# Depthwise-convolution taps for one of the four channel tiles moved from VectorE to GpSimd during attention

A Trainium2 kernel in raw Bass, reviewed for correctness before it was run.

## The reference

~~~python
import jax, jax.numpy as jnp
from jax import lax
import numpy as np
D_MODEL = 1024
BATCH = 1
SEQ = 512
DEPTH = 2
CHUNK = 64
Q_BLOCK = 128
MLA_HEADS = 8
MLA_NOPE = 64
MLA_ROPE = 32
MLA_V = 64
Q_LORA = 384
KV_LORA = 256
ROPE_THETA = 10000.0
FOX_HEADS = 8
FOX_HEAD_DIM = 64
CONV_CHANNELS = 512
CONV_WIDTH = 31
FFN_HIDDEN = -(-8 * D_MODEL // (3 * 256)) * 256
N_BRANCHES = 3
RMS_EPS = 1e-6
LN_EPS = 1e-5
IN_SIZES = (
    Q_LORA,
    KV_LORA,
    MLA_ROPE,
    FOX_HEADS * FOX_HEAD_DIM,
    FOX_HEADS * FOX_HEAD_DIM,
    FOX_HEADS * FOX_HEAD_DIM,
    FOX_HEADS,
    2 * CONV_CHANNELS,
    N_BRANCHES * D_MODEL,
)
IN_WIDTH = int(sum(IN_SIZES))
IN_SPLITS = [int(v) for v in np.cumsum(IN_SIZES)[:-1]]
kernel_name = "hybrid_mla_fox_conformer_gated"
def rmsnorm(x, g):
    xf = x.astype(jnp.float32)
    y = xf * lax.rsqrt(jnp.mean(xf * xf, axis=-1, keepdims=True) + RMS_EPS)
    return (y * g.astype(jnp.float32)).astype(x.dtype)
def layernorm(x, g, b):
    xf = x.astype(jnp.float32)
    mu = jnp.mean(xf, axis=-1, keepdims=True)
    var = jnp.mean(jnp.square(xf - mu), axis=-1, keepdims=True)
    y = (xf - mu) * lax.rsqrt(var + LN_EPS)
    return (y * g.astype(jnp.float32) + b.astype(jnp.float32)).astype(x.dtype)
def apply_rope(x, cos, sin):
    half = x.shape[-1] // 2
    x1 = x[..., :half].astype(jnp.float32)
    x2 = x[..., half:].astype(jnp.float32)
    return jnp.concatenate([x1 * cos - x2 * sin, x2 * cos + x1 * sin], axis=-1).astype(x.dtype)
def block_attention(q, k, v, scale, diag_mask, cum=None):
    S = q.shape[2]
    outs = []
    for q0 in range(0, S, Q_BLOCK):
        q1 = q0 + Q_BLOCK
        s = jnp.einsum('bhqd,bhkd->bhqk', q[:, :, q0:q1], k[:, :, :q1]).astype(jnp.float32) * scale
        if cum is not None:
            s = s + cum[:, :, q0:q1, None] - cum[:, :, None, :q1]
        mask = jnp.concatenate([jnp.ones((Q_BLOCK, q0), dtype=bool), diag_mask], axis=1)
        s = jnp.where(mask, s, -jnp.inf)
        p = jax.nn.softmax(s, axis=-1).astype(v.dtype)
        outs.append(jnp.einsum('bhqk,bhkd->bhqd', p, v[:, :, :q1]))
    return jnp.concatenate(outs, axis=2)
def causal_depthwise_conv(u, w, b):
    y = lax.conv_general_dilated(
        u, w[:, None, :], window_strides=(1,), padding=[(CONV_WIDTH - 1, 0)],
        dimension_numbers=('NWC', 'WIO', 'NWC'), feature_group_count=u.shape[-1])
    return y + b
def setup_inputs(seed: int = 0) -> dict:
    key = jax.random.key(seed)
    ks = jax.random.split(key, 24)
    f32 = jnp.float32
    L = DEPTH
    def nrm(k, shape, fan_in, scale=1.0):
        return jax.random.normal(k, shape, f32) * (scale * fan_in ** -0.5)
    def gain(k, shape):
        return 1.0 + 0.05 * jax.random.normal(k, shape, f32)
    out_scale = (2.0 * DEPTH) ** -0.5
    x = jax.random.normal(ks[0], (BATCH, SEQ, D_MODEL), f32)
    positions = (jax.random.randint(ks[1], (BATCH, 1), 0, 4096, dtype=jnp.int32)
                 + jnp.arange(SEQ, dtype=jnp.int32)[None, :])
    b_forget = (jnp.linspace(1.0, 6.0, FOX_HEADS, dtype=f32)[None, :]
                + 0.1 * jax.random.normal(ks[10], (L, FOX_HEADS), f32))
    return {
        "x": x,
        "positions": positions,
        "norm_mix_g": gain(ks[2], (L, D_MODEL)),
        "w_in": nrm(ks[3], (L, D_MODEL, IN_WIDTH), D_MODEL),
        "b_gate": 0.01 * jax.random.normal(ks[4], (L, N_BRANCHES * D_MODEL), f32),
        "q_norm_g": gain(ks[5], (L, Q_LORA)),
        "w_uq": nrm(ks[6], (L, Q_LORA, MLA_HEADS * (MLA_NOPE + MLA_ROPE)), Q_LORA),
        "kv_norm_g": gain(ks[7], (L, KV_LORA)),
        "w_ukv": nrm(ks[8], (L, KV_LORA, MLA_HEADS * (MLA_NOPE + MLA_V)), KV_LORA),
        "b_forget": b_forget,
        "dw_kernel": nrm(ks[11], (L, CONV_WIDTH, CONV_CHANNELS), CONV_WIDTH),
        "dw_bias": 0.01 * jax.random.normal(ks[12], (L, CONV_CHANNELS), f32),
        "conv_ln_g": gain(ks[13], (L, CONV_CHANNELS)),
        "conv_ln_b": 0.01 * jax.random.normal(ks[14], (L, CONV_CHANNELS), f32),
        "w_bo_a": nrm(ks[15], (L, MLA_HEADS * MLA_V, D_MODEL), MLA_HEADS * MLA_V),
        "w_bo_b": nrm(ks[16], (L, FOX_HEADS * FOX_HEAD_DIM, D_MODEL), FOX_HEADS * FOX_HEAD_DIM),
        "w_bo_c": nrm(ks[17], (L, CONV_CHANNELS, D_MODEL), CONV_CHANNELS),
        "w_out": nrm(ks[18], (L, D_MODEL, D_MODEL), D_MODEL, out_scale),
        "norm_ffn_g": gain(ks[19], (L, D_MODEL)),
        "w_ffn_gate": nrm(ks[20], (L, D_MODEL, FFN_HIDDEN), D_MODEL),
        "w_ffn_up": nrm(ks[21], (L, D_MODEL, FFN_HIDDEN), D_MODEL),
        "w_ffn_down": nrm(ks[22], (L, FFN_HIDDEN, D_MODEL), FFN_HIDDEN, out_scale),
        "final_norm_g": gain(ks[23], (D_MODEL,)),
    }
def reference(x, positions, norm_mix_g, w_in, b_gate, q_norm_g, w_uq, kv_norm_g, w_ukv,
              b_forget, dw_kernel, dw_bias, conv_ln_g, conv_ln_b, w_bo_a, w_bo_b, w_bo_c,
              w_out, norm_ffn_g, w_ffn_gate, w_ffn_up, w_ffn_down, final_norm_g):
    B, S, _ = x.shape
    inv_freq = 1.0 / (ROPE_THETA ** (jnp.arange(0, MLA_ROPE, 2, dtype=jnp.float32) / MLA_ROPE))
    ang = positions.astype(jnp.float32)[..., None] * inv_freq
    cos, sin = jnp.cos(ang), jnp.sin(ang)
    idx = jnp.arange(Q_BLOCK)
    chunk_mask = (idx[:, None] // CHUNK) >= (idx[None, :] // CHUNK)
    frame_mask = idx[:, None] >= idx[None, :]
    mla_scale = (MLA_NOPE + MLA_ROPE) ** -0.5
    fox_scale = FOX_HEAD_DIM ** -0.5
    for l in range(DEPTH):
        h = rmsnorm(x, norm_mix_g[l])
        proj = jnp.einsum('bsd,dn->bsn', h, w_in[l])
        (c_q, c_kv, k_r, q_b, k_b, v_b, f_logit, conv_in, gate_logit) = jnp.split(proj, IN_SPLITS, axis=-1)
        q_a = (rmsnorm(c_q, q_norm_g[l]) @ w_uq[l]).reshape(B, S, MLA_HEADS, MLA_NOPE + MLA_ROPE)
        q_rope = apply_rope(q_a[..., MLA_NOPE:], cos[:, :, None, :], sin[:, :, None, :])
        kv = (rmsnorm(c_kv, kv_norm_g[l]) @ w_ukv[l]).reshape(B, S, MLA_HEADS, MLA_NOPE + MLA_V)
        k_rope = apply_rope(k_r, cos, sin)
        k_rope = jnp.broadcast_to(k_rope[:, :, None, :], (B, S, MLA_HEADS, MLA_ROPE))
        qa = jnp.concatenate([q_a[..., :MLA_NOPE], q_rope], axis=-1).transpose(0, 2, 1, 3)
        ka = jnp.concatenate([kv[..., :MLA_NOPE], k_rope], axis=-1).transpose(0, 2, 1, 3)
        va = kv[..., MLA_NOPE:].transpose(0, 2, 1, 3)
        o_a = block_attention(qa, ka, va, mla_scale, chunk_mask)
        o_a = o_a.transpose(0, 2, 1, 3).reshape(B, S, MLA_HEADS * MLA_V) @ w_bo_a[l]
        log_f = jax.nn.log_sigmoid(f_logit.astype(jnp.float32) + b_forget[l].astype(jnp.float32))
        cum = jnp.cumsum(log_f, axis=1).transpose(0, 2, 1)
        qf = q_b.reshape(B, S, FOX_HEADS, FOX_HEAD_DIM).transpose(0, 2, 1, 3)
        kf = k_b.reshape(B, S, FOX_HEADS, FOX_HEAD_DIM).transpose(0, 2, 1, 3)
        vf = v_b.reshape(B, S, FOX_HEADS, FOX_HEAD_DIM).transpose(0, 2, 1, 3)
        o_b = block_attention(qf, kf, vf, fox_scale, frame_mask, cum)
        o_b = o_b.transpose(0, 2, 1, 3).reshape(B, S, FOX_HEADS * FOX_HEAD_DIM) @ w_bo_b[l]
        u = conv_in[..., :CONV_CHANNELS] * jax.nn.sigmoid(conv_in[..., CONV_CHANNELS:])
        u = causal_depthwise_conv(u, dw_kernel[l], dw_bias[l])
        u = jax.nn.silu(layernorm(u, conv_ln_g[l], conv_ln_b[l]))
        o_c = u @ w_bo_c[l]
        g = jax.nn.sigmoid(gate_logit + b_gate[l])
        g_a, g_b, g_c = jnp.split(g, N_BRANCHES, axis=-1)
        y = g_a * o_a + g_b * o_b + g_c * o_c
        x = x + y @ w_out[l]
        h = rmsnorm(x, norm_ffn_g[l])
        ff = jax.nn.silu(h @ w_ffn_gate[l]) * (h @ w_ffn_up[l])
        x = x + ff @ w_ffn_down[l]
    return rmsnorm(x, final_norm_g)
_drawn_inputs = setup_inputs
def setup_inputs(seed=0):
    import zlib
    import numpy as np
    out = dict(_drawn_inputs(seed))
    spreads = {}
    factors = {'norm_mix_g': 3.176,
     'b_gate': 8.0,
     'q_norm_g': 8.0,
     'kv_norm_g': 8.0,
     'dw_bias': 8.0,
     'conv_ln_g': 3.938,
     'conv_ln_b': 8.0}
    for name, (base, spread) in spreads.items():
        noise = np.random.default_rng([zlib.crc32(name.encode()), seed]).standard_normal(out[name].shape)
        drawn = base * np.exp(spread * noise) if base else spread * noise
        out[name] = __import__('jax').numpy.asarray(drawn.astype(out[name].dtype))
    for name, factor in factors.items():
        out[name] = (out[name] * factor).astype(out[name].dtype)
    return out
~~~

## The kernel before

This version passed the check below.

Parts that the change does not touch are left out, as marked.

~~~python
from contextlib import ExitStack, contextmanager
import numpy as np
import concourse.bass as bass
from concourse import mybir
F32 = mybir.dt.float32
F32R = mybir.dt.float32r
BF16 = mybir.dt.bfloat16
I32 = mybir.dt.int32
ALU = mybir.AluOpType
ACT = mybir.ActivationFunctionType
AX_X = mybir.AxisListType.X
P = 128
DEPTH, D, T = 2, 1024, 512
DT = D // P
TT = T // P
Q_LORA, KV_LORA = 384, 256
NOPE, ROPE, VDIM, HEADS = 64, 32, 64, 8
PAIRS = HEADS // 2
CONV, TAPS = 512, 31
CT = CONV // P
FFN = 2816
FT = FFN // P
THETA = 10000.0
RMS_EPS, LN_EPS = 1e-6, 1e-5
MLA_SCALE = (NOPE + ROPE) ** -0.5
FOX_SCALE = NOPE ** -0.5
CHUNK_MASK = 64
MASKED = -1e30
C_Q = 0
C_KV = C_Q + Q_LORA
C_KR = C_KV + KV_LORA
C_QB = C_KR + ROPE
C_KB = C_QB + HEADS * NOPE
C_VB = C_KB + HEADS * NOPE
C_F = C_VB + HEADS * NOPE
C_CONV = C_F + HEADS
C_GATE = C_CONV + 2 * CONV
IN_WIDTH = C_GATE + 3 * D
PARAMS = (("norm_mix_g", 8), ("norm_ffn_g", 8), ("b_gate", 24), ("q_norm_g", 3), ("kv_norm_g", 2), ("dw_bias", 4),
          ("conv_ln_g", 4), ("conv_ln_b", 4))
R_MIX, R_FFN, R_BG, R_Q, R_KV, R_DWB, R_LNG, R_LNB = (sum(n for _, n in PARAMS[:i]) for i in range(8))
ROWS = sum(n for _, n in PARAMS)
G_ROWS = [DEPTH * sum(n for _, n in PARAMS[:i]) + (DT if i else 0) for i in range(8)]
PARAM_ROWS = DEPTH * ROWS + DT
MISC = 2 * ROPE + HEADS
CONV_CH, LAT_CH, UP_CH, QKV_CH, MERGE_CH, OUT_CH, FFN_CH, DOWN_CH = 8, 8, 8, 12, 48, 8, 44, 24
CHUNKS = CONV_CH + LAT_CH + UP_CH + QKV_CH + MERGE_CH + OUT_CH + FFN_CH + DOWN_CH
TILES = 8 + 6 + 14 + 12 + 48 + 8 + 44 + 8
EVENTS = 8 + 8 + 14 + 12 + 48 + 8 + 44 + 24
EVACS = TILES - 8
BANKS = 4
STEPS = 2 * HEADS * TT
RAW, SPLIT = 4, 2
DOWN_K = (8, 8, 6)
RAW_CREDIT, EVAC_CREDIT, EXP_CREDIT, TURN_CREDIT, O_CREDIT, STD_CREDIT = RAW, BANKS, BANKS, 2, 1, 1
CONV_TAPS = (0, 0, 1, 1, 2, 2, 3, 3)
UP_TAPS = (1, 1, 0, 0, 0, 0, 1, 1)
LN_TURNS = 3
PASS2_TURNS = D // P // 2
SWISH = ((), (0, 1), (2,), (3,))
FEED = ("v0", "q0", "k0", "v1", "q1", "k1", "v2", "q2", "k2", "v3", "q3", "k3", "g0", "g1", "g2", "g3", "g4", "g5")
FEED_STEPS = (4, 3, 3, 4, 3, 4, 3, 4, 3, 3, 4, 3, 4, 3, 4, 3, 4, 3)
FEED_END = [sum(FEED_STEPS[:n + 1]) - 1 for n in range(len(FEED))]
FEED_UNITS = [u for n in FEED_STEPS for u in {3: (3, 3, 2), 4: (2, 2, 2, 2)}[n]] + [3, 3]
GATES_AHEAD = 3
CUM_LOADS = {8: 0, 10: 1, 13: 2, 15: 3}
V_TURN_STEPS = {12: 0, 20: 1, 28: 2, 36: 3}
PASS1 = [(3, c) for c in range(4)] + [(j, c) for j in range(GATES_AHEAD) for c in (2, 3)] + [(j, c) for j in range(4, 8) for c in range(4)]
PASS1_TAPS = [3, 3, 2, 2] + [1] * 6 + [3, 3, 2, 2]
STEP_TAPS = [1 + (g % 3 == 1) if g < 62 else 0 for g in range(64)]
TAP_LIST = [(0, k) for k in range(sum(CONV_TAPS) + sum(UP_TAPS))]
TAP_LIST += [(c, k) for k in range(TAPS) for c in (1, 2, 3, 0) if (c, k) not in TAP_LIST]
STEP_TAPS[61] += CT * TAPS - sum(CONV_TAPS) - sum(UP_TAPS) - sum(PASS1_TAPS) - sum(STEP_TAPS)
assert min(STEP_TAPS) >= 0 and sum(FEED_UNITS) == 8 * len(FEED) + 6 and FEED_END[-1] == 61
P_AT = (0, P, 3 * P, 6 * P)
P_T_STEP = 3 * P
P_T_SIZE = 3 * P_T_STEP + T
CHUNK_LIST = (
    [(1024, None, 1, 1)] * 2 + [(512, None, 1, 1)] * 2 + [(1024, None, 1, 1)] * 2 + [(0, "misc", 1, 2)] * 2
    + [(1024, None, 1, 1)] * 8
    + [(768, None, 2, 3)] * 2 + [(384, None, 1, 3)] * 2 + [(512, None, 2, 2)] * 4
    + [(1024, None, 1, 1)] * 12
    + [(1024, None, 1, 1)] * (2 * GATES_AHEAD) + [(1024 if c < 2 else 512, None, 1, 1) for _, c in PASS1]
    + [(1024, None, 1, 1), (512, None, 1, 1)] * 8
    + [(1024, None, 1, 1)] * 8
    + [(1024, None, 1, 1)] * 44
    + [(P * k, None, 1, 1) for k in DOWN_K] * 8
)
assert len(CHUNK_LIST) == CHUNKS and sum(c[2] for c in CHUNK_LIST) == EVENTS
RING_COUNTS = [16 * sum(c[3] for c in CHUNK_LIST[i::RAW]) for i in range(RAW)]
SQUARES, FEEDS = 5 + CT + 2 * DT, 5 + CT + DT + DT + FT + DT
LAT_AT = {2: (0, 1), 3: (2,), 4: (3, 4)}
LAST = (len(PASS1) + 16 + 8 + FFN // P * 2 + 8) % BANKS
UP_TILES = (2, 2, 1, 1, 2, 2, 2, 2)
HALVES = [(i + ROPE // 2) % ROPE for i in range(ROPE)]
LAT, CONVS, UP, QKV, MERGE, MERGE2, OUT, FF, DOWN = 0, 8, 16, 24, 36, 68, 84, 92, 136
OWN = 1 + 1 + 4 + 2 + STEPS + DT + 1 + FT
TWO_PI = 2 * np.pi
ROUND = 1.5 * 2.0 ** 23
PI_PARTS = (6.28125, 4058 / 2.0 ** 21, 3.0199160e-7)
PI_DOWN = 3.1415925
def split_views(kind, size, to, of):
    H = ROPE // 2
# ... lines 104 to 121 left out
def repeat(eng, times, per):
    with eng.Fori(0, times) as i:
# ... lines 124 to 130 left out
        for (c, by), (_, n, dyn) in zip(per, old):
            c.n, c.dyn = n + by * times, dyn
def layers(per):
    for l in range(DEPTH):
        old = [c.n for c, _ in per]
# ... lines 136 to 138 left out
def trunk(nc, dram, out):
    KB = 1024
# ... lines 141 to 235 left out
    with ExitStack() as ctx:
        bank = [ctx.enter_context(nc.psum_tensor(f"bank{i}", [P, 512], F32)) for i in range(8)]
        s_bank, t_bank, o_bank, stat_bank = bank[0:4], bank[4:6], bank[6], bank[7]
        def sem(name):
            return ctx.enter_context(nc.semaphore(name))
# ... lines 241 to 269 left out
        vt_done = sem("vt_done")
        v_ready = sem("v_ready")
        ones_put = sem("ones_put")
        mask_zero = sem("mask_zero")
        mask_put = sem("mask_put")
        score_done = sem("score_done")
        max_ready = sem("max_ready")
        exp_done = sem("exp_done")
        norm_done = sem("norm_done")
        turn_done = sem("turn_done")
        turn_out = sem("turn_out")
        pv_done = sem("pv_done")
        o_hi_done = sem("o_hi_done")
        o_lo_done = sem("o_lo_done")
        tap_done = sem("tap_done")
        centred = sem("centred")
        conv_pre = sem("conv_pre")
        conv_out = sem("conv_out")
        y_ready = sem("y_ready")
        ff_ready = sem("ff_ready")
        out_tile = sem("out_tile")
        out_turned = sem("out_turned")
        out_scaled = sem("out_scaled")
        out_copied = sem("out_copied")
        put_done = sem("put_done")
        in_x = sem("in_x")
        in_par = sem("in_par")
        in_dw = sem("in_dw")
        in_const = sem("in_const")
        in_pos = sem("in_pos")
        in_bf = sem("in_bf")
# ... lines 301 to 312 left out
        def _(sp):
# ... lines 314 to 325 left out
            def keys(l, pair):
                sp.wait_ge(cum_ready, l + 1)
                sp.wait_ge(score_done, l * STEPS + 8 * (pair + 1))
                sp.dma_start(k_t[NOPE:NOPE + 1, 2 * pair:2 * pair + 2, :],
                             f_sum[2 * ROPE + 2 * pair:2 * ROPE + 2 * pair + 2, :]).then_inc(cum_put[pair], 16)
# ... lines 331 to 391 left out
                        block_of(w_gate, row, DT, i * (2 * P) + e * P)
                        block_of(w_up, row, DT, i * (2 * P) + e * P)
                for i in range(2):
                    for e in range(4):
                        for b in range(3):
                            block_of(w_down, l * FFN + 8 * b * P, DOWN_K[b], i * (4 * P) + e * P)
            for t in range(TT):
                sp.wait_ge(out_scaled, t + 1)
                sp.wait_ge(out_copied, TT + t + 1)
                sp.dma_start(out[t * P:(t + 1) * P, :], out_rows[:, t, :]).then_inc(put_done, 16)
            sp.wait_ge(put_done, TT * 16)
        @block.gpsimd
        def _(pool):
            sq, zero, stat = Count(), Count(), Count()
            score, pv, evac, fed, ohi, ol = Count(), Count(), Count(EVAC_CREDIT), Count(DT), Count(O_CREDIT), Count(O_CREDIT)
            own, fz, rt, op = Count(), Count(), Count(), Count()
            def clear(acc):
                nc.gpsimd.memset(acc[:], 0.0).then_inc(acc_zero, 1)
                pool.wait_ge(acc_zero, zero.add())
            def add_square(acc, ring, i):
                pool.wait_ge(sq_ready, sq.add())
                nc.gpsimd.tensor_tensor(acc[:], acc[:], ring[i % 2][:], ALU.add).then_inc(sq_added, 1)
                pool.wait_ge(sq_added, sq.value)
            def pair_low(pair):
                hi_out, lo_out = (oa_hi, ob_hi)[pair // PAIRS], (oa_lo, ob_lo)[pair // PAIRS]
                pool.wait_ge(o_hi_done, ohi.add())
                nc.gpsimd.tensor_tensor(lo_out[:, pair % PAIRS, :], o_raw[:], hi_out[:, pair % PAIRS, :].bitcast(F32),
                                        ALU.subtract).then_inc(o_lo_done, 1)
                pool.wait_ge(o_lo_done, ol.add())
                passed(pool)
            for s, credit in ((lo_done, RAW_CREDIT), (evac_done, EVAC_CREDIT), (exp_done, EXP_CREDIT),
                              (turn_out, TURN_CREDIT), (o_hi_done, O_CREDIT), (o_lo_done, O_CREDIT), (std_ready, STD_CREDIT)):
                pool.sem_inc(s, credit)
            nc.gpsimd.memset(ones[:], 1.0).then_inc(zero_ok, 1)
            nc.gpsimd.memset(eps_t[:, 0:1], RMS_EPS).then_inc(zero_ok, 1)
            nc.gpsimd.memset(eps_t[:, 1:2], LN_EPS).then_inc(zero_ok, 1)
            nc.gpsimd.memset(eps_t[:, 2:3], RMS_EPS / MLA_SCALE ** 2).then_inc(zero_ok, 1)
            nc.gpsimd.memset(u_pad[:, :, 0:TAPS - 1], 0.0).then_inc(zero_ok, 1)
            clear(x_acc)
            for j in range(DT):
                add_square(x_acc, x_sq, j)
            for l in layers([(sq, SQUARES), (zero, 5), (stat, 6), (score, STEPS), (pv, HEADS),
                                      (evac, EVACS), (fed, FEEDS), (ohi, HEADS), (ol, HEADS), (own, 2), (fz, 1), (rt, 2), (op, PAIRS)]):
                pool.wait_ge(stat_done, stat.add())
                passed(pool)
                clear(lat_acc)
                for j in range(3):
                    add_square(lat_acc, lat_sq, j)
                pool.wait_ge(stat_done, stat.add())
                passed(pool)
                clear(lat_acc)
                for j in range(2):
                    add_square(lat_acc, lat_sq, j + 1)
                stat.add()
                F = slice(2 * ROPE, MISC)
                pool.wait_ge(evac_done, evac.add(6))
                passed(pool)
                nc.gpsimd.tensor_scalar(key_a[F, :], misc_t[F, :], b_l[F, :], 0.0, ALU.add, ALU.min).then_inc(forget_m, 1)
                nc.gpsimd.tensor_scalar(misc_t[F, :], misc_t[F, :], b_l[F, :], None, ALU.add).then_inc(pool_own, 1)
                pool.wait_ge(forget_m, fz.add())
                passed(pool)
                nc.gpsimd.tensor_scalar(f_sum[F, :], key_a[F, :], 2.0, None, ALU.mult).then_inc(pool_own, 1)
                pool.wait_ge(pool_own, own.add(2))
                nc.gpsimd.tensor_tensor(f_sum[F, :], f_sum[F, :], misc_t[F, :], ALU.subtract).then_inc(forget_z, 1)
                pool.wait_ge(forget_z, fz.value)
                M = slice(NOPE + ROPE, NOPE + ROPE + TT)
                nc.gpsimd.memset(q_t[M, :, :], 0.0).then_inc(mask_zero, 1)
                nc.gpsimd.memset(k_t[M, :, :], 0.0).then_inc(mask_zero, 1)
                pool.wait_ge(mask_zero, 2 * (l + 1))
                half = ones[M, 0:CHUNK_MASK].unsqueeze(1).broadcast_to([TT, HEADS, CHUNK_MASK])
                for b in range(TT):
                    mine = ident[M, NOPE + ROPE + b:NOPE + ROPE + b + 1]
                    first, second = b * P, b * P + CHUNK_MASK
                    nc.gpsimd.tensor_scalar(q_t[M, :, first:first + CHUNK_MASK], half, mine, None, ALU.mult).then_inc(mask_put, 1)
                    nc.gpsimd.tensor_scalar(k_t[M, :, second:second + CHUNK_MASK], half, mine, MASKED, ALU.mult, ALU.mult).then_inc(mask_put, 1)
                evac.add(CONV_CH + 2)
                for g in range(HEADS):
                    if g % 4 == 0:
                        pool.wait_ge(rope_turned, rt.add())
                    rows = slice(ROPE * (g % 4), ROPE * (g % 4 + 1))
                    nc.gpsimd.tensor_tensor(q_t[NOPE:NOPE + ROPE, g, :], rope_t[rows, g // 4 * 2, :],
                                            rope_t[rows, g // 4 * 2 + 1, :], ALU.add).then_inc(rope_put, 1)
                evac.add(12)
                for pair in range(2 * PAIRS):
                    if pair < PAIRS:
                        pool.wait_ge(score_done, score.add(8))
                        passed(pool)
                        nc.gpsimd.memset(q_t[NOPE:NOPE + 1, 2 * pair:2 * pair + 2, :], 1.0).then_inc(ones_put, 1)
                        pool.wait_ge(ones_put, op.add())
                    if pair:
                        pair_low(pair - 1)
                pair_low(2 * PAIRS - 1)
                score.add(STEPS // 2)
                pool.wait_ge(pv_done, pv.add(HEADS))
                passed(pool)
                clear(ln_acc)
                for j in range(CT):
                    add_square(ln_acc, ln_sq, j)
                stat.add(2)
                pool.wait_ge(feed_lo, fed.add(5 + CT))
                passed(pool)
                clear(x_acc)
                for j in range(DT):
                    add_square(x_acc, x_sq, j)
                pool.wait_ge(stat_done, stat.add())
                passed(pool)
                clear(x_acc)
# ... lines 499 to 503 left out
        def _(act):
# ... lines 505 to 508 left out
            def split(i):
                size, kind, _, dmas = CHUNK_LIST[i % CHUNKS]
                slot = i % RAW
                act.wait_ge(raw_ready[slot], rr[slot].add(16 * dmas))
                act.wait_ge(mm_done, ev.add(CHUNK_LIST[(i - 2) % CHUNKS][2]))
                last = None
                for to, of in split_views(kind, size, w_hi[i % SPLIT], raw[slot]):
                    last = nc.scalar.copy(to, of)
                last.then_inc(hi_done, 1)
            def feed(src, gain, hi, sq, i, first=False):
                nc.scalar.activation(hi, src, ACT.Copy, scale=gain).then_inc(feed_hi, 1)
                if not first:
                    act.wait_ge(sq_added, sqa.value - 1)
# ... lines 522 to 530 left out
            def attention():
# ... lines 532 to 540 left out
                def pair_out(pair):
                    hi_out = (oa_hi, ob_hi)[pair // PAIRS]
                    act.wait_ge(pv_done, ohi.add())
                    act.wait_ge(o_lo_done, olo.value)
                    olo.add()
                    nc.scalar.copy(o_raw[:], o_bank[:])
                    nc.scalar.copy(hi_out[:, pair % PAIRS, :], o_bank[:]).then_inc(o_hi_done, 1)
                for g in range(STEPS):
                    pair, s = g // 8, g % 8
# ... lines 550 to 575 left out
            act.dma_start(par_rows[DEPTH * DT:(DEPTH + 1) * DT, :], dram["final_norm_g"].rearrange("(r c) -> r c", c=P)).then_inc(in_par, 16)
            act.dma_start(dw_rows[0:DEPTH * TAPS, :], dram["dw_kernel"]).then_inc(in_dw, 16)
            with nc.allow_non_contiguous_dma("16 biases"):
                act.dma_start(b_f[2 * ROPE:MISC, :], dram["b_forget"].rearrange("l h -> h l")).then_inc(in_bf, 16)
            act.wait_ge(angles, 2)
            nc.scalar.activation(cos_t[:], tmp[2][:], ACT.Sin).then_inc(trig, 1)
            nc.scalar.activation(sin_t[:], tmp[3][:], ACT.Sin, scale=const_sb[:, 3 * P + 1:3 * P + 2]).then_inc(trig, 1)
            act.wait_ge(par_turned, 1)
            nc.scalar.copy(params[:], t_bank[0][:, 0:PARAM_ROWS]).then_inc(par_ok, 1)
# ... lines 585 to 593 left out
            act.wait_ge(par_turned, 2)
            nc.scalar.copy(dwk[:], t_bank[1][:, 0:CT * DEPTH * TAPS].rearrange("p (c k) -> p c k", c=CT)).then_inc(par_ok, 1)
            act.wait_ge(zero_ok, 4)
            for l in layers([(ev, EVENTS), (evac, EVACS), (sqa, SQUARES), (stat, 6), (own, 1), (lr, 5), (mt, EVENTS), (olo, HEADS), (vt, 8),
# ... lines 598 to 692 left out
                def pass2(i, turn=0):
                    for c in range(4):
# ... lines 695 to 697 left out
                        if c % 2 == 0:
                            act.wait_ge(evac_done, evac.value)
                            nc.scalar.activation(gate[e][:], tmp[e][:], ACT.Sigmoid,
                                                 bias=par[:, bass.ds(i * 2 + (R_BG + 2 * DT + e), 1)]).then_inc(sig_done, 1)
                        else:
                            act.wait_ge(y_ready, yr.add())
# ... lines 704 to 707 left out
                with repeat(act, 2, [(ev, 4), (evac, 4), (sqa, 4), *((r, 16) for r in rr)]) as i:
                    for c in range(4):
                        split(OUT + c + 2)
                        act.wait_ge(evac_done, evac.add())
                        j = i * 4 + c
                        feed(tile_of(x_t, j), par[:, bass.ds(j + R_FFN, 1)], tile_of(h_hi, j), x_sq, c)
                def hidden(i, first=False):
                    for c in range(4):
# ... lines 716 to 719 left out
                        if c % 2 == 0:
                            act.wait_ge(evac_done, evac.value)
                            nc.scalar.activation(tmp[1][:], tmp[0][:], ACT.Sigmoid).then_inc(sig_done, 1)
                        else:
                            act.wait_ge(ff_ready, fr.add())
                            nc.scalar.copy(tile_of(f_hi, i * 2 + c // 2), tmp[2][:]).then_inc(feed_hi, 1)
                hidden(0, True)
                with repeat(act, FT // 2 - 1, [(ev, 4), (evac, 4), (fr, 2), *((r, 16) for r in rr)]) as i:
                    hidden(i + 1)
                for i in range(2):
                    for c in range(12):
# ... lines 731 to 733 left out
                        if c % 3 == 2:
                            act.wait_ge(evac_done, evac.add())
                            j = i * 4 + c // 3
                            if not last:
# ... lines 738 to 743 left out
                        if last and i == 1 and c == 2:
                            act.wait_ge(out_turned, TT)
                            for t in range(TT):
                                nc.scalar.copy(tmp[t][:], bank[TT + t][:]).then_inc(out_copied, 1)
            act.wait_ge(stat_done, stat.add())
            nc.scalar.activation(std_col[:], s_bank[LAST][:, 0:TT], ACT.Sqrt, scale=1.0 / D, bias=eps_t[:, 0:1]).then_inc(std_ready, 1)
# ... lines 750 to 754 left out
        def _(dve):
# ... lines 756 to 759 left out
            def mine(ins):
                ins.then_inc(dve_own, 1)
                dve.wait_ge(dve_own, own.add())
            def mine_later(ins):
                ins.then_inc(dve_own, 1)
                own.add()
            def mine_now():
                dve.wait_ge(dve_own, own.value)
            def split(i):
                size, kind = CHUNK_LIST[i % CHUNKS][:2]
                dve.wait_ge(hi_done, hi.add())
                h, last = w_hi[i % SPLIT], None
                for (to, of), (part, _) in zip(split_views(kind, size, w_lo[i % SPLIT], raw[i % RAW]),
# ... lines 773 to 776 left out
            def tile_ready():
                dve.wait_ge(mm_done, mm.add())
                tiles[0] += 1
                return (tiles[0] - 1) % BANKS
# ... lines 781 to 783 left out
            def evacuated_here():
                dve.wait_ge(evac_done, out_n.value)
            def scaled(to, b, by, rows=slice(0, P), scale=None):
                if scale is None:
# ... lines 788 to 796 left out
            def factor(root_t, to):
                dve.wait_ge(std_ready, std.add())
                nc.vector.reciprocal(to[:], root_t[:]).then_inc(rstd_ready, 1)
                dve.wait_ge(rstd_ready, rst.add())
                passed(dve)
            def part_of_factor(n, root_t, to):
                if n == 0:
                    dve.wait_ge(std_ready, std.add())
                part = slice(n * P, (n + 1) * P)
                ins = nc.vector.reciprocal(to[:, part], root_t[:, part])
                if n == 3:
                    ins.then_inc(rstd_ready, 1)
                    dve.wait_ge(rstd_ready, rst.add())
            last_tile = [None]
            def tap(c, k):
                if taps.n % (CT * TAPS):
                    dve.wait_ge(tap_done, taps.value - (last_tile[0] not in (None, c)))
                last_tile[0] = c
                if k == 0:
                    ins = nc.vector.tensor_scalar(c_acc[:, c, :], u_pad[:, c, 0:T], dwk_l[:, c, 0:1],
                                                  par[:, R_DWB + c:R_DWB + c + 1], ALU.mult, ALU.add)
                else:
                    ins = nc.vector.scalar_tensor_tensor(c_acc[:, c, :], u_pad[:, c, k:k + T], dwk_l[:, c, k:k + 1],
                                                         c_acc[:, c, :], ALU.mult, ALU.add)
                ins.then_inc(tap_done, 1)
                taps.add()
            def attention():
                def normalise(g):
                    q = g % 4
                    dve.wait_ge(exp_done, ex.add())
                    mine(nc.vector.reciprocal(row_inv[:, q:q + 1], row_sum[:, q:q + 1]))
                    p = p_b[:, P_AT[q]:P_AT[q] + (q + 1) * P]
                    nc.vector.tensor_scalar(p, p, row_inv[:, q:q + 1], None, ALU.mult).then_inc(norm_done, 1)
                def put(name):
                    dve.wait_ge(mm_done, mm.add())
                    kind, pair = name[0], int(name[1])
                    if kind == "g":
# ... lines 834 to 888 left out
            def first_split(i):
                dve.wait_ge(hi_done, hi.add())
                nc.vector.tensor_tensor(w_lo[i][:], raw[i][:], w_hi[i][:].bitcast(F32), ALU.subtract).then_inc(lo_done, 1)
            dve.wait_ge(par_ok, 1)
            for j in range(DT + 2):
                if j < DT:
                    dve.wait_ge(x_turned, j + 1)
                    nc.vector.tensor_copy(x_t[:, j, :], s_bank[j % BANKS][:]).then_inc(x_ready, 1)
                if j >= 2:
                    feed_low(x_t[:, j - 2, :], params[:, j - 2:j - 1], h_hi[:, j - 2, :], h_lo[:, j - 2, :])
                if j == 4:
                    first_split(0)
            first_split(1)
            dve.wait_ge(par_ok, 2)
            dve.wait_ge(trig, 2)
            dve.wait_ge(in_bf, 16)
            dve.wait_ge(zero_ok, 5)
            for l in layers([(hi, CHUNKS), (mm, EVENTS), (out_n, EVACS), (own, OWN), (taps, CT * TAPS), (sg, 4 + 4 + 24 + 22),
                                     (fh, FEEDS), (std, 5), (score, STEPS), (ex, STEPS),
                                     (krp, 4), (vt, 8), (fl, 1), (ce, CT), (rst, 5), (stat, 6)]):
                dve.wait_ge(feed_lo, fh.value)
                for (_, rows), g, r in zip(PARAMS, G_ROWS, (R_MIX, R_FFN, R_BG, R_Q, R_KV, R_DWB, R_LNG, R_LNB)):
                    nc.vector.tensor_copy(par[:, r:r + rows], params[:, bass.ds(l * rows + g, rows)])
                nc.vector.tensor_copy(par[:, ROWS:ROWS + DT], params[:, bass.ds(l * DT + DT, DT)])
                nc.vector.tensor_copy(b_l[2 * ROPE:MISC, :], b_f[2 * ROPE:MISC, bass.ds(l, 1)])
                mine(nc.vector.tensor_copy(dwk_l[:], dwk[:, :, bass.ds(l * TAPS, TAPS)]))
                taps_left = iter(TAP_LIST)
                j = 0
                for c in range(LAT_CH):
                    if c == 0:
                        split(c + 2)
                        factor(x_std, rstd_x)
                    if c in (0, 1, 3, 4, 5):
# ... lines 922 to 931 left out
                F = slice(2 * ROPE, MISC)
                for c in range(CONV_CH):
# ... lines 934 to 936 left out
                    if c % 2 == 1:
                        evacuated_here()
                        dve.wait_ge(sig_done, sg.add())
                        mine(nc.vector.tensor_tensor(u_pad[:, c // 2, TAPS - 1:], tmp[2][:], tmp[1][:], ALU.mult))
                    if c == 0:
# ... lines 942 to 952 left out
                    for j in LAT_AT.get(c, ()):
                        nc.vector.scalar_tensor_tensor(c_raw[:, j, :], c_raw[:, j, :], par[:, R_Q + j:R_Q + j + 1],
                                                       (rstd_q if j < 3 else rstd_kv)[:], ALU.mult, ALU.mult).then_inc(lat_ready, 1)
                    for _ in range(CONV_TAPS[c]):
                        tap(*next(taps_left))
                    if c == 6:
                        dve.wait_ge(forget_l, fl.add())
                        dve.wait_ge(forget_m, fl.value)
                        nc.vector.tensor_tensor_scan(f_sum[F, :], tmp[3][F, :], key_a[F, :], 0.0, ALU.add, ALU.subtract).then_inc(cum_ready, 1)
                for c in range(UP_CH):
                    for m in range(UP_TILES[c]):
# ... lines 964 to 984 left out
                vt.add(4)
                dve.wait_ge(kr_put, krp.add(4))
                attention()
                for m, (j, c) in enumerate(PASS1):
# ... lines 989 to 992 left out
                    else:
                        by = q_t[:, 2 * j + c - 2, :] if j < GATES_AHEAD else gate[c - 2][:]
                        dve.wait_ge(sig_done, sg.add())
                        evacuated(nc.vector.tensor_tensor((y_sum[0], tmp[3])[c - 2][:], s_bank[b][:], by, ALU.mult))
                    if c == 3:
# ... lines 998 to 1003 left out
                    if (turn, c) == (0, 1):
                        dve.wait_ge(stat_done, l * 6 + 4)
                        for k in range(CT):
                            nc.vector.scalar_tensor_tensor(c_acc[:, k, :], stat_bank[:], -1.0 / CONV, c_acc[:, k, :],
                                                           ALU.mult, ALU.add).then_inc(centred, 1)
                    if turn == 1 and c >= 1:
                        for n in ((0, 1), (2,), (3,))[c - 1]:
                            part_of_factor(n, ln_std, ln_rstd)
                    if (turn, c) == (2, 0):
# ... lines 1013 to 1015 left out
                        for k in range(CT):
                            nc.vector.tensor_scalar(c_acc[:, k, :], c_acc[:, k, :], par[:, R_LNG + k:R_LNG + k + 1],
                                                    par[:, R_LNB + k:R_LNB + k + 1], ALU.mult, ALU.add).then_inc(conv_pre, 1)
                    if turn == 2 and c >= 1:
                        for k in SWISH[c - 1]:
# ... lines 1021 to 1097 left out
        def _(pe):
# ... lines 1099 to 1143 left out
            def attention(l, rhs):
                fed = ev.value + EVAC_CREDIT
                units = [(n, k) for n in range(len(FEED) + 1) for k in range(DT)]
                def logits(g):
# ... lines 1148 to 1150 left out
                    if g % 8 == 0 and kind == 1:
                        pe.wait_ge(evac_done, fed + FEED.index(f"k{pair % PAIRS}") + 1)
                        pe.wait_ge(ones_put, op.add())
                        pe.wait_ge(cum_put[pair % PAIRS], 16 * (l + 1))
                    rows = (NOPE + ROPE + TT, NOPE + 1)[kind]
                    pe.wait_ge(exp_done, ex.add())
# ... lines 1157 to 1161 left out
                def unit():
                    n, k = units.pop(0)
                    bank_t = stat_bank if n < len(FEED) else s_bank[0]
                    if k == 0:
# ... lines 1166 to 1168 left out
                        if n == len(FEED):
                            pe.wait_ge(exp_done, ex.value + 1)
                        pe.wait_ge(evac_done, fed + min(n, len(FEED) - 1))
                        ev.add()
                    w = slice(k * P, (k + 1) * P)
# ... lines 1174 to 1179 left out
                def turn(g):
                    q = g % 4
                    pe.wait_ge(norm_done, nm.add())
                    pe.wait_ge(turn_out, to.value - 1)
                    to.add()
# ... lines 1185 to 1188 left out
                def turn_fox_values(v):
                    pe.wait_ge(evac_done, fed + FEED.index(f"v{v}") + 1)
                    pe.wait_ge(o_hi_done, pairs_in.value)
                    vr.add()
                    for t in range(TT):
                        ins = nc.tensor.transpose(o_bank[:, t * P:(t + 1) * P], tmp[v % 2][:, t * P:(t + 1) * P], ident[:])
                    ins.then_inc(vt_done, 1)
                def values(pair, ago):
                    pe.wait_ge(o_hi_done, pairs_in.value)
                    pairs_in.add()
                    pe.wait_ge(v_ready, vr.value)
                    pe.wait_ge(turn_out, to.value - ago)
                    for k in range(TT):
# ... lines 1202 to 1208 left out
                pe.wait_ge(evac_act, ea.value - 1)
                pe.wait_ge(rope_put, rp.add(HEADS))
                pe.wait_ge(kr_put, krp.add(4))
                pe.wait_ge(mask_put, 2 * TT * (l + 1))
                logits(0)
# ... lines 1214 to 1236 left out
            for j in range(DT):
                if j >= BANKS:
                    pe.wait_ge(x_ready, j - BANKS + 1)
                for t in range(TT):
                    ins = nc.tensor.transpose(s_bank[j % BANKS][:, t * P:(t + 1) * P], x_rows[:, t, j * P:(j + 1) * P], ident[:])
                ins.then_inc(x_turned, 1)
            pe.wait_ge(in_dw, 16)
            R = DEPTH * TAPS
            for c in range(CT):
                ins = nc.tensor.transpose(t_bank[1][:, c * R:(c + 1) * R], dw_rows[0:R, c * P:(c + 1) * P], ident[0:R, 0:R])
            ins.then_inc(par_turned, 1)
            pe.wait_ge(x_ready, BANKS + 1)
            pe.wait_ge(zero_ok, 1)
            pe.wait_ge(const_ok, 3)
            for l in layers([(lo, CHUNKS), (ev, EVACS), (ea, 8), (fl, FEEDS), (sqa, SQUARES), (std, 5), (ex, STEPS),
                                    (nm, STEPS), (to, STEPS), (pairs_in, HEADS), (vr, 8), (taps, CT * TAPS), (rp, HEADS), (krp, 4), (op, PAIRS)]):
                chunk(0, h, fresh=True)
                fl.add(DT)
                statistic(x_acc, DT)
                chunk(LAT + 1, h)
                chunk(LAT + 2, h, k_tiles=4, last=False)
                chunk(LAT + 3, h, k_tiles=4, k0=4, first=False)
                chunk(LAT + 4, h)
                chunk(LAT + 5, h)
                statistic(lat_acc, 3)
                chunk(LAT + 6, h, k_tiles=4, cols=MISC, rows=MISC, last=False)
                chunk(LAT + 7, h, k_tiles=4, k0=4, cols=MISC, rows=MISC, first=False)
                statistic(lat_acc, 2)
                for c in range(CONV_CH):
                    chunk(CONVS + c, h)
                cq = lambda k: (c_hi[:, k, :], c_lo[:, k, :])
# ... lines 1268 to 1282 left out
                      between=lambda m: turn_values(0, 1, True) if m == 1 else None)
                chunk(UP + 7, ckv, tiles=2, k_tiles=2, cols=2 * P, bank_free=lambda m: after_dense(2 + m),
                      between=lambda m: turn_values(1 + m, 1, True))
                attention(l, h)
                outs = [lambda k, a=a, b=b: (a[:, k, :], b[:, k, :]) for a, b in ((oa_hi, oa_lo), (ob_hi, ob_lo), (oc_hi, oc_lo))]
                for m, (j, c) in enumerate(PASS1):
                    turn = j - (DT - LN_TURNS) if j >= DT - LN_TURNS else None
                    if m == 0:
                        continue
                    if m < BANKS:
                        pe.wait_ge(exp_done, ex.value + 1 + m)
                    if c == 2:
                        pe.wait_ge(o_lo_done, pairs_in.value)
                    chunk(MERGE + 2 * GATES_AHEAD + m, h if c < 2 else outs[c - 2], k_tiles=DT if c < 2 else PAIRS)
                    if (turn, c) == (0, 0):
                        pe.wait_ge(tap_done, taps.add(CT * TAPS))
                        for k in range(CT):
                            ins = nc.tensor.matmul(stat_bank[:], ones[:], c_acc[:, k, :], start=(k == 0), stop=(k == CT - 1))
                        ins.then_inc(stat_done, 1)
                    if (turn, c) == (1, 0):
                        statistic(ln_acc, CT)
                fl.add(CT)
                with repeat(pe, DT // 2, [(lo, 4), (ev, 4)]):
                    for c in range(4):
                        if c == 1:
                            pe.wait_ge(feed_lo, fl.value)
                        chunk(MERGE2 + c, outs[2] if c % 2 else h, k_tiles=CT if c % 2 else DT)
                y = lambda k: (y_hi[:, k, :], y_lo[:, k, :])
                with repeat(pe, 2, [(lo, 4), (ev, 4)]):
                    for c in range(4):
                        chunk(OUT + c, y, fresh=(c == 0))
# ... lines 1314 to 1353 left out
def kernel(**inputs):
# ... lines 1355 to 1378 left out
    for name, a in arrays.items():
        dram[name[3:]] = nc.dram_tensor(name, a.shape, mybir.dt.from_np(a.dtype), kind="ExternalInput").ap()
    out = nc.dram_tensor("out_x", (T, D), F32, kind="ExternalOutput").ap()
# ... lines 1382 to 1385 left out
~~~

## The change

The causal depthwise convolution ran all 124 taps per layer on VectorE, interleaved with attention. This version gives channel tile 3 to GpSimd, which runs 31 taps around its `pair_low` calls, each but tap 0 as a product into `tmp[3]` followed by an add into `c_acc`. VectorE keeps three tiles and 93 taps, with a thinner per-step schedule. TensorE waits for both engines before it forms the layernorm mean.

~~~diff
--- before.py
+++ after.py
@@ -66,12 +66,14 @@
 CUM_LOADS = {8: 0, 10: 1, 13: 2, 15: 3}
 V_TURN_STEPS = {12: 0, 20: 1, 28: 2, 36: 3}
 PASS1 = [(3, c) for c in range(4)] + [(j, c) for j in range(GATES_AHEAD) for c in (2, 3)] + [(j, c) for j in range(4, 8) for c in range(4)]
 PASS1_TAPS = [3, 3, 2, 2] + [1] * 6 + [3, 3, 2, 2]
-STEP_TAPS = [1 + (g % 3 == 1) if g < 62 else 0 for g in range(64)]
+DVE_TILES, POOL_TILE = 3, 3
+POOL_TAPS = (4, 4, 4, 4, 4, 4, 4, 3)
+STEP_TAPS = [0 if g > 61 else 1 - (g % 5 == 4) for g in range(64)]
 TAP_LIST = [(0, k) for k in range(sum(CONV_TAPS) + sum(UP_TAPS))]
-TAP_LIST += [(c, k) for k in range(TAPS) for c in (1, 2, 3, 0) if (c, k) not in TAP_LIST]
-STEP_TAPS[61] += CT * TAPS - sum(CONV_TAPS) - sum(UP_TAPS) - sum(PASS1_TAPS) - sum(STEP_TAPS)
+TAP_LIST += [(c, k) for k in range(TAPS) for c in (1, 2, 0) if (c, k) not in TAP_LIST]
+STEP_TAPS[61] += DVE_TILES * TAPS - sum(CONV_TAPS) - sum(UP_TAPS) - sum(PASS1_TAPS) - sum(STEP_TAPS)
 assert min(STEP_TAPS) >= 0 and sum(FEED_UNITS) == 8 * len(FEED) + 6 and FEED_END[-1] == 61
 P_AT = (0, P, 3 * P, 6 * P)
 P_T_STEP = 3 * P
 P_T_SIZE = 3 * P_T_STEP + T
@@ -281,8 +283,10 @@
         pv_done = sem("pv_done")
         o_hi_done = sem("o_hi_done")
         o_lo_done = sem("o_lo_done")
         tap_done = sem("tap_done")
+        pool_tap = sem("pool_tap")
+        pool_product = sem("pool_product")
         centred = sem("centred")
         conv_pre = sem("conv_pre")
         conv_out = sem("conv_out")
         y_ready = sem("y_ready")
@@ -403,9 +407,9 @@
         @block.gpsimd
         def _(pool):
             sq, zero, stat = Count(), Count(), Count()
             score, pv, evac, fed, ohi, ol = Count(), Count(), Count(EVAC_CREDIT), Count(DT), Count(O_CREDIT), Count(O_CREDIT)
-            own, fz, rt, op = Count(), Count(), Count(), Count()
+            own, fz, rt, op, taps, products = (Count() for _ in range(6))
             def clear(acc):
                 nc.gpsimd.memset(acc[:], 0.0).then_inc(acc_zero, 1)
                 pool.wait_ge(acc_zero, zero.add())
             def add_square(acc, ring, i):
@@ -418,8 +422,20 @@
                 nc.gpsimd.tensor_tensor(lo_out[:, pair % PAIRS, :], o_raw[:], hi_out[:, pair % PAIRS, :].bitcast(F32),
                                         ALU.subtract).then_inc(o_lo_done, 1)
                 pool.wait_ge(o_lo_done, ol.add())
                 passed(pool)
+            def tap(k):
+                c = POOL_TILE
+                if k == 0:
+                    ins = nc.gpsimd.tensor_scalar(c_acc[:, c, :], u_pad[:, c, 0:T], dwk_l[:, c, 0:1],
+                                                  par[:, R_DWB + c:R_DWB + c + 1], ALU.mult, ALU.add)
+                else:
+                    pool.wait_ge(pool_tap, taps.value)
+                    nc.gpsimd.tensor_scalar(tmp[3][:], u_pad[:, c, k:k + T], dwk_l[:, c, k:k + 1], None, ALU.mult).then_inc(pool_product, 1)
+                    pool.wait_ge(pool_product, products.add())
+                    ins = nc.gpsimd.tensor_tensor(c_acc[:, c, :], c_acc[:, c, :], tmp[3][:], ALU.add)
+                ins.then_inc(pool_tap, 1)
+                taps.add()
             for s, credit in ((lo_done, RAW_CREDIT), (evac_done, EVAC_CREDIT), (exp_done, EXP_CREDIT),
                               (turn_out, TURN_CREDIT), (o_hi_done, O_CREDIT), (o_lo_done, O_CREDIT), (std_ready, STD_CREDIT)):
                 pool.sem_inc(s, credit)
             nc.gpsimd.memset(ones[:], 1.0).then_inc(zero_ok, 1)
@@ -430,9 +446,9 @@
             clear(x_acc)
             for j in range(DT):
                 add_square(x_acc, x_sq, j)
             for l in layers([(sq, SQUARES), (zero, 5), (stat, 6), (score, STEPS), (pv, HEADS),
-                                      (evac, EVACS), (fed, FEEDS), (ohi, HEADS), (ol, HEADS), (own, 2), (fz, 1), (rt, 2), (op, PAIRS)]):
+                                      (evac, EVACS), (fed, FEEDS), (ohi, HEADS), (ol, HEADS), (own, 2), (fz, 1), (rt, 2), (op, PAIRS), (taps, TAPS), (products, TAPS - 1)]):
                 pool.wait_ge(stat_done, stat.add())
                 passed(pool)
                 clear(lat_acc)
                 for j in range(3):
@@ -479,8 +495,10 @@
                         nc.gpsimd.memset(q_t[NOPE:NOPE + 1, 2 * pair:2 * pair + 2, :], 1.0).then_inc(ones_put, 1)
                         pool.wait_ge(ones_put, op.add())
                     if pair:
                         pair_low(pair - 1)
+                    for _ in range(POOL_TAPS[pair]):
+                        tap(taps.n - l * TAPS)
                 pair_low(2 * PAIRS - 1)
                 score.add(STEPS // 2)
                 pool.wait_ge(pv_done, pv.add(HEADS))
                 passed(pool)
@@ -808,9 +826,9 @@
                     ins.then_inc(rstd_ready, 1)
                     dve.wait_ge(rstd_ready, rst.add())
             last_tile = [None]
             def tap(c, k):
-                if taps.n % (CT * TAPS):
+                if taps.n % (DVE_TILES * TAPS):
                     dve.wait_ge(tap_done, taps.value - (last_tile[0] not in (None, c)))
                 last_tile[0] = c
                 if k == 0:
                     ins = nc.vector.tensor_scalar(c_acc[:, c, :], u_pad[:, c, 0:T], dwk_l[:, c, 0:1],
@@ -902,9 +920,9 @@
             dve.wait_ge(par_ok, 2)
             dve.wait_ge(trig, 2)
             dve.wait_ge(in_bf, 16)
             dve.wait_ge(zero_ok, 5)
-            for l in layers([(hi, CHUNKS), (mm, EVENTS), (out_n, EVACS), (own, OWN), (taps, CT * TAPS), (sg, 4 + 4 + 24 + 22),
+            for l in layers([(hi, CHUNKS), (mm, EVENTS), (out_n, EVACS), (own, OWN), (taps, DVE_TILES * TAPS), (sg, 4 + 4 + 24 + 22),
                                      (fh, FEEDS), (std, 5), (score, STEPS), (ex, STEPS),
                                      (krp, 4), (vt, 8), (fl, 1), (ce, CT), (rst, 5), (stat, 6)]):
                 dve.wait_ge(feed_lo, fh.value)
                 for (_, rows), g, r in zip(PARAMS, G_ROWS, (R_MIX, R_FFN, R_BG, R_Q, R_KV, R_DWB, R_LNG, R_LNB)):
@@ -1248,9 +1266,9 @@
             pe.wait_ge(x_ready, BANKS + 1)
             pe.wait_ge(zero_ok, 1)
             pe.wait_ge(const_ok, 3)
             for l in layers([(lo, CHUNKS), (ev, EVACS), (ea, 8), (fl, FEEDS), (sqa, SQUARES), (std, 5), (ex, STEPS),
-                                    (nm, STEPS), (to, STEPS), (pairs_in, HEADS), (vr, 8), (taps, CT * TAPS), (rp, HEADS), (krp, 4), (op, PAIRS)]):
+                                    (nm, STEPS), (to, STEPS), (pairs_in, HEADS), (vr, 8), (taps, DVE_TILES * TAPS), (rp, HEADS), (krp, 4), (op, PAIRS)]):
                 chunk(0, h, fresh=True)
                 fl.add(DT)
                 statistic(x_acc, DT)
                 chunk(LAT + 1, h)
@@ -1294,9 +1312,10 @@
                     if c == 2:
                         pe.wait_ge(o_lo_done, pairs_in.value)
                     chunk(MERGE + 2 * GATES_AHEAD + m, h if c < 2 else outs[c - 2], k_tiles=DT if c < 2 else PAIRS)
                     if (turn, c) == (0, 0):
-                        pe.wait_ge(tap_done, taps.add(CT * TAPS))
+                        pe.wait_ge(tap_done, taps.add(DVE_TILES * TAPS))
+                        pe.wait_ge(pool_tap, (l + 1) * TAPS)
                         for k in range(CT):
                             ins = nc.tensor.matmul(stat_bank[:], ones[:], c_acc[:, k, :], start=(k == 0), stop=(k == CT - 1))
                         ins.then_inc(stat_done, 1)
                     if (turn, c) == (1, 0):
~~~

## The check

The check is the build for the chip, then a run in the instruction-level simulator with its race detector on. The run must end, and the outputs must be finite and agree with the reference within bounds. The ways it can end:

A. it passes
B. a data race: two accesses to the same memory (SBUF, PSUM or DRAM) that nothing orders, a PSUM bank conflict among them
C. a semaphore race: a wait that different increments can meet, or an increment or clear that is not ordered with a wait and can change what the wait sees
D. deadlock or hang: instructions wait on each other for ever, whether the build finds the cycle, the simulator stops, or the run times out
E. NaN or inf turns up in an output or on the way
F. wrong values: finite, but they differ from the reference by more than the check allows
G. a read of memory that was never written or still holds another tile's data, or an access out of bounds
H. the build refuses the kernel: no space, an operand or instruction that the hardware rules do not allow, or a check of the builder such as low-precision accumulation
I. the chip stops the program with an error

## The review, before the run

**`tmp[3]` as GpSimd scratch (least trusted).** Inside a tap the order is closed. The product is waited for by `pool.wait_ge(pool_product, products.add())`. The next tap overwrites `tmp[3]` only after `pool.wait_ge(pool_tap, taps.value)`, which covers the add that read it.

Earlier in the layer, `tmp[3]` feeds VectorE's `tensor_tensor_scan` in conv step 6. GpSimd's first tap follows `score_done` at 8 steps. That comes from TensorE after it has consumed weight splits VectorE made later than the scan, so the order is transitive.

Afterwards, VectorE writes `tmp[3]` at pass-one entry m=3, through `(y_sum[0], tmp[3])[c - 2]`. TensorE's m=2 chunk first does `pe.wait_ge(o_lo_done, pairs_in.value)`, which needs `pair_low(7)`. GpSimd issues `pair_low(7)` after tap 30, and instructions of one engine complete in order. The kernel already relies on that rule, for example in the ScalarE split where only `last.then_inc(hi_done, 1)` signals. VectorE then waits on `mm_done` for m=3, so this reuse is ordered, though indirectly.

What remains open is the omitted attention code. The visible Fox values use `tmp[v % 2]`, so tiles 0 and 1. The six early gates are read back from `q_t`, and their feed steps fit direct writes there once each pair's scores are done. If MLA values are staged in `tmp`, their transposes would have to come well before step 8. An unseen use of `tmp[3]`, or an alias to it, would be a race.

**`c_acc` tile 3.** Only GpSimd writes it until the mean. TensorE reads it after `pe.wait_ge(pool_tap, (l + 1) * TAPS)`, and VectorE centres it after `stat_done`. VectorE's concurrent taps touch tiles 0 to 2 only. Safe.

**`u_pad`, `dwk_l`, `par`.** VectorE writes them before the score matmuls are released. GpSimd zeroed the pad columns itself, and VectorE waited for that with `zero_ok` 5. Next-layer rewrites follow `pool_tap`, TensorE, then `stat_done`. Safe.

**GpSimd counts.** `POOL_TAPS` is 7·4+3 = 31. `taps` grows by 31 and `products` by 30 per layer, matching `(taps, TAPS), (products, TAPS - 1)`. In layer 1 `taps.n - l * TAPS` starts at 0 again. The first product wait is 31, and `pool_product` ended layer 0 at 30. TensorE waits for 31, then 62. Both semaphores are incremented by one engine only.

**VectorE counts.**
- Conv taps are 12, up-projection taps 4 and pass-one taps 26.
- The steps give 62−12 = 50 and step 61 gains 1, so the total is 93 = 3·31.
- `TAP_LIST` has 16+77 = 93 entries, so `next(taps_left)` neither runs out nor leaves any over.
- VectorE and TensorE both use `DVE_TILES * TAPS`.

**Relaxed tap wait.** A tap on a new tile waits for `taps.value - 1`. While tile 0 is ahead the sequence is 1,2,1,2, so the same tile returns after two taps. Its previous tap is exactly the last one the wait covers. Later the period is three. Safe.

**Deadlock.** A GpSimd tap waits only on GpSimd's own semaphores. `pair_low(pair - 1)` precedes the taps, so they only delay the next pair. All taps precede `pair_low(7)`, which TensorE already needed at m=2, so the new wait at m=14 adds no cycle.

**Legality and numerics.** Everything is in SBUF; GpSimd touches no PSUM. GpSimd already runs `tensor_scalar` with a pointer scalar and `tensor_tensor` add. Two pointer scalars in tap 0 are new on this engine, but both operands already serve VectorE's same instruction and should share fp32. Tap order per channel is unchanged, and the split multiply and add stays in fp32. Tap 0 writes the whole row, so nothing uninitialised is read.

Chances: A 0.78, B 0.10, C 0.02, D 0.03, E 0.01, F 0.02, G 0.01, H 0.03, I 0.00.

Forecast: A

## The result

The version failed with a data race.

~~~text
RaceCondition: Serialization hazard (Pool instruction with Q7 core 4 writing SBUF partitions 64-79 then Pool instruction with Q7 core 0 writing SBUF partitions 64-79): the earlier instruction is Pool instruction #56 and engine Pool is only synchronized with Pool instructions through #55 when the current instruction issues; two Q7 cores both reading, or both writing, the same 16 SBUF partitions at the same time can corrupt data and hang the Pool engine (seen on trn2 hardware). Make the Pool engine wait for the earlier instruction's completion before it issues the current one.
Earlier instruction:
I-1187 :  PL TensorTensor wait:S[pool_product]>=3 out=[dt.float32@c_acc_72_set+1536:[[2048, 128], [1, 512]]] in=[dt.float32@c_acc_72_set+1536:[[2048, 128], [1, 512]], dt.float32@tmp3_66_set:[[512, 128], [1, 512]]] op=AluOpType.add  update:S[pool_tap]++1
Current instruction:
I-1190 :  PL Memset out=[dt.float32@q_t_91_set+263168:[[4096, 1], [1, 1024]]] mode=Const constant=1065353216  update:S[ones_put]++1
~~~

## The repair

A later version passed the same check. Against the failing version:

~~~diff
--- before.py
+++ after.py
@@ -423,24 +423,23 @@
                                         ALU.subtract).then_inc(o_lo_done, 1)
                 pool.wait_ge(o_lo_done, ol.add())
                 passed(pool)
             def tap(k):
                 c = POOL_TILE
                 if k == 0:
                     ins = nc.gpsimd.tensor_scalar(c_acc[:, c, :], u_pad[:, c, 0:T], dwk_l[:, c, 0:1],
                                                   par[:, R_DWB + c:R_DWB + c + 1], ALU.mult, ALU.add)
                 else:
-                    pool.wait_ge(pool_tap, taps.value)
                     nc.gpsimd.tensor_scalar(tmp[3][:], u_pad[:, c, k:k + T], dwk_l[:, c, k:k + 1], None, ALU.mult).then_inc(pool_product, 1)
                     pool.wait_ge(pool_product, products.add())
                     ins = nc.gpsimd.tensor_tensor(c_acc[:, c, :], c_acc[:, c, :], tmp[3][:], ALU.add)
                 ins.then_inc(pool_tap, 1)
-                taps.add()
+                pool.wait_ge(pool_tap, taps.add())
             for s, credit in ((lo_done, RAW_CREDIT), (evac_done, EVAC_CREDIT), (exp_done, EXP_CREDIT),
                               (turn_out, TURN_CREDIT), (o_hi_done, O_CREDIT), (o_lo_done, O_CREDIT), (std_ready, STD_CREDIT)):
                 pool.sem_inc(s, credit)
             nc.gpsimd.memset(ones[:], 1.0).then_inc(zero_ok, 1)
             nc.gpsimd.memset(eps_t[:, 0:1], RMS_EPS).then_inc(zero_ok, 1)
             nc.gpsimd.memset(eps_t[:, 1:2], LN_EPS).then_inc(zero_ok, 1)
             nc.gpsimd.memset(eps_t[:, 2:3], RMS_EPS / MLA_SCALE ** 2).then_inc(zero_ok, 1)
             nc.gpsimd.memset(u_pad[:, :, 0:TAPS - 1], 0.0).then_inc(zero_ok, 1)
             clear(x_acc)
~~~

## Which parts matter

Each of these was run through the same check:

- only the part of the repair at lines 432 to 432 (from `pool.wait_ge(pool_tap, taps.value)`) of the failing version: failed with a data race ("RaceCondition: Single-core race (core 0) / WRITE(tmp3_66) without proper synchronization with prior op READ(tmp3_66) which is Pool instruction #52, but this WRITE is only synchronized with Pool instructions through #51. / Prior Instruction I-1178 :  PL TensorTensor wait:S[pool_product]>=1 out=[dt.float32@c_acc_72_set+1536:[[2048, 128], [1, 512]]] in=[dt.float32@c_acc_72_set+1536:[[2048, 128], [1, 512]], dt.float32@tmp3_66_set:[[512, 128], [1, 512]]] op=AluOpType.add  update:S[pool_tap]++1")
- only the part of the repair at lines 437 to 437 (from `taps.add()`) of the failing version: passed the check

## Why

The fault is where `tap` puts its wait. Each tap after the first starts with `pool.wait_ge(pool_tap, taps.value)`, and every tap ends with `ins.then_inc(pool_tap, 1)` and a bare `taps.add()`. On GpSimd, the `pool_tap` increment of a tap is therefore awaited at most by the next tap; TensorE waits only for the layer's full count. The last tap of a group has no next tap before other GpSimd work follows.

`POOL_TAPS[0]` is 4, so after the first pair's work GpSimd runs taps k = 0 to 3. Tap 0 makes no product, so the add that waits for `S[pool_product]>=3` is the add of k = 3, the last of the group. That is the earlier instruction, I-1187.

The loop then reaches pair 1. It waits for `score_done`, calls `passed(pool)` and issues the `memset` of `q_t[NOPE:NOPE + 1, 2 * pair:2 * pair + 2, :]`. The offset in the message confirms the trip: 64·4096 + 1024 = 263168, which is partition 64 and heads 2 and 3, so pair 1. The wait on `ones_put` comes after this instruction.

The numbers fit. The product and the add of k = 3 are consecutive GpSimd instructions, and only the product had been waited for. GpSimd is thus synchronized through #55 while the add is #56.

The two instructions share no bytes: one writes `c_acc`, the other `q_t`. The objection concerns cores and partitions. The add covers 128 partitions from 0, and the tool gives partitions 64-79 of it to core 4. The memset starts at partition 64, and the tool gives the same block to core 0. This reads as cores counted from an instruction's start partition; the message implies that, and no text shown states it. With nothing awaited between them, two cores can write one block at once.

By the code, the groups after pairs 1 and 2 are followed by the same kind of memset in pairs 2 and 3. The run stopped at the first, so those are not run.

The repair has two parts, and the runs of parts decide between them.

- `pool.wait_ge(pool_tap, taps.add())` at the end of `tap` is the cure. Alone it passed the check. GpSimd now waits for every tap to complete before it issues anything else, so the order is real and not merely hidden from the checker.
- Removing `pool.wait_ge(pool_tap, taps.value)` has nothing to do with the cure. Once the end wait exists, the leading one asks for a value already reached. Removed alone, it brought a different race: a write of `tmp3_66` against the read by the add of k = 1 (`S[pool_product]>=1`). That line had been protecting the scratch tile.

The tap counts, the VectorE and TensorE changes and the `layers` entries were kept unchanged.

The evidence does not settle whether the unawaited last tap would also have raced later, for instance with VectorE's reuse of `tmp[3]` in the merge. One wait per group in place of one per tap is not run.

## On a chip

The tool message says that two Q7 cores both writing the same 16 partitions at once "can corrupt data and hang the Pool engine (seen on trn2 hardware)", so the harm is not confined to the checker. The Trainium skill's "GPSIMD Engine Reference" supports part of the mechanism, since a core may start the next Pool instruction while others still work on the previous one. It also gives core k partitions 16k to 16k+15 of every instruction, which would put partitions 64-79 on core 4 both times, and the harm it reports is stale reads. That two cores meet here, and the write-against-write harm, rest on the tool message alone.

## The review in hindsight

The premise in the `tmp[3]` paragraph speaks only of completion: "GpSimd issues `pair_low(7)` after tap 30, and instructions of one engine complete in order." The support offered was ScalarE's split, which signals only on its last instruction. That was carried over to GpSimd unchecked. The run stopped long before tap 30, so it does not show that sentence false; but in-order completion would not hold back the start of the next instruction. GpSimd is eight cores, and "GPSIMD Engine Reference" in the Trainium skill says that consecutive Pool instructions are no barrier between them.

The review was right that "Inside a tap the order is closed", but it did not follow GpSimd from the end of a group to the `memset`. It worked buffer by buffer, so a hazard between `c_acc` and `q_t`, which share no bytes, could not appear.

The visible code showed the missing wait, though not how cores map to partitions. `clear`, `add_square` and `pair_low` each wait right after their own instruction, and the `memset` is followed by its wait on `ones_put`. Of these helpers, only the new `tap` leaves its wait to the next call. Following GpSimd from the fourth tap to its next instruction leads to a `memset` starting at partition `NOPE` = 64, after an add over all 128 partitions, with no wait on `pool_tap` between them.

The counts of taps and products agreed with the run as far as it went, and B was given 0.10.

## What to carry to other kernels

When work moves to GpSimd, do not rely on its program order: list its instructions in issue order across helper boundaries and loop trips, and find what orders each one's completion before the next that depends on its bytes or overwrites them, and before the next that covers the same 16 partitions with a different start partition. In the second case the tensors need not overlap: by the tool message, two cores both reading or both writing the same 16 partitions is a hazard.

A helper that awaits its previous call at entry leaves its last call unawaited on that engine when other work follows. Waiting at the end of the helper closed that gap here and made the entry wait redundant; removing the entry wait without the end wait raced.
